# Compression projection of the sparse-attention mixer: full-precision operands in place of the high/low split, with matching changes to weight loading and row selection

A Trainium2 kernel in Tile, reviewed for correctness before it was run.

## The reference

~~~python
import math
import numpy as np
import jax
import jax.numpy as jnp
from jax import lax
D_MODEL = 1024
BATCH = 1
SEQ = 256
DEPTH = 2
HEAD_DIM = 64
N_MIXERS = 4
GROUP_WIDTH = D_MODEL // N_MIXERS
N_HEADS = GROUP_WIDTH // HEAD_DIM
ROPE_THETA = 10000.0
EPS = 1e-6
Q_BLOCK = 128
NEG_INF = -1e30
NSA_CMP_LEN = 32
NSA_CMP_STRIDE = 16
NSA_SLC_LEN = 64
NSA_TOP_N = 16
NSA_WINDOW = 512
NSA_FORCED_LOCAL = 2
DIFF_HALF = HEAD_DIM // 2
MLSTM_CHUNK = 64
MLSTM_CONV = 4
DILATED_PATTERNS = ((128, 1), (512, 4), (2048, 16))
DILATED_PAD = 2048
D_FF = ((8 * D_MODEL + 3 * 256 - 1) // (3 * 256)) * 256
IN_SPLITS = (
    GROUP_WIDTH,
    HEAD_DIM, HEAD_DIM,
    HEAD_DIM, HEAD_DIM,
    HEAD_DIM, HEAD_DIM,
    3 * N_HEADS,
    GROUP_WIDTH, GROUP_WIDTH, GROUP_WIDTH,
    GROUP_WIDTH, GROUP_WIDTH,
    N_HEADS, N_HEADS, GROUP_WIDTH,
    GROUP_WIDTH, GROUP_WIDTH, GROUP_WIDTH,
)
D_IN = sum(IN_SPLITS)
kernel_name = 'hybrid_nsa_diff_mlstm_dilated_trunk'
def rmsnorm(x, g):
    xf = x.astype(jnp.float32)
    y = xf * lax.rsqrt(jnp.mean(xf * xf, axis=-1, keepdims=True) + EPS)
    return (y * g.astype(jnp.float32)).astype(x.dtype)
def rope_tables(seq, dim):
    inv = 1.0 / (ROPE_THETA ** (jnp.arange(0, dim, 2, dtype=jnp.float32) / dim))
    ang = jnp.arange(seq, dtype=jnp.float32)[:, None] * inv[None, :]
    return jnp.cos(ang), jnp.sin(ang)
def apply_rope(x, cos, sin):
    shape = (cos.shape[0],) + (1,) * (x.ndim - 3) + (cos.shape[1],)
    c, s = cos.reshape(shape), sin.reshape(shape)
    xf = x.astype(jnp.float32)
    half = x.shape[-1] // 2
    x1, x2 = xf[..., :half], xf[..., half:]
    return jnp.concatenate([x1 * c - x2 * s, x1 * s + x2 * c], axis=-1).astype(x.dtype)
def masked_softmax(s, mask, return_lse=False):
    s = jnp.where(mask, s.astype(jnp.float32), NEG_INF)
    m = jnp.max(s, axis=-1, keepdims=True)
    e = jnp.where(mask, jnp.exp(s - m), 0.0)
    z = jnp.sum(e, axis=-1, keepdims=True)
    z_safe = jnp.where(z > 0, z, 1.0)
    p = e / z_safe
    if return_lse:
        return p, (m + jnp.log(z_safe))[..., 0]
    return p
def sweep_query_blocks(fn, seq):
    out = lax.map(fn, jnp.arange(seq // Q_BLOCK) * Q_BLOCK)
    out = jnp.moveaxis(out, 0, 1)
    return out.reshape((out.shape[0], seq) + out.shape[3:])
def nsa_mixer(q, k_cmp, v_cmp, k_slc, v_slc, k_win, v_win, gate_pre, cmp_pos, cmp_w, cos, sin):
    bsz, seq = q.shape[0], q.shape[1]
    scale = HEAD_DIM ** -0.5
    t_pos = jnp.arange(seq)
    n_cmp = (seq - NSA_CMP_LEN) // NSA_CMP_STRIDE + 1
    blk_idx = np.arange(n_cmp)[:, None] * NSA_CMP_STRIDE + np.arange(NSA_CMP_LEN)[None, :]
    def compress(t, pos_emb, w):
        blocks = t[:, blk_idx] + pos_emb
        return blocks.reshape(bsz, n_cmp, NSA_CMP_LEN * HEAD_DIM) @ w
    kc = compress(k_cmp, cmp_pos[0], cmp_w[0])
    vc = compress(v_cmp, cmp_pos[1], cmp_w[1])
    cmp_end = jnp.arange(n_cmp) * NSA_CMP_STRIDE + NSA_CMP_LEN - 1
    cmp_mask = cmp_end[None, :] <= t_pos[:, None]
    p_cmp = masked_softmax(jnp.einsum('bshd,bnd->bhsn', q, kc) * scale, cmp_mask)
    o_cmp = jnp.einsum('bhsn,bnd->bshd', p_cmp.astype(vc.dtype), vc)
    n_slc = seq // NSA_SLC_LEN
    top_n = min(NSA_TOP_N, n_slc)
    ratio_s, ratio_c = NSA_SLC_LEN // NSA_CMP_STRIDE, NSA_CMP_LEN // NSA_CMP_STRIDE
    jj = np.arange(n_slc)[:, None, None]
    src = ratio_s * jj - np.arange(ratio_s)[None, :, None] - np.arange(ratio_c)[None, None, :]
    ok = (src >= 0) & (src < n_cmp)
    cmp_to_slc = np.zeros((n_cmp, n_slc), np.float32)
    np.add.at(cmp_to_slc, (np.where(ok, src, 0), np.broadcast_to(jj, src.shape)), ok.astype(np.float32))
    importance = jnp.einsum('bhsn,nj->bsj', p_cmp, jnp.asarray(cmp_to_slc))
    blk = jnp.arange(n_slc)[None, :]
    cur = (t_pos // NSA_SLC_LEN)[:, None]
    forced = (blk == 0) | ((blk <= cur) & (blk > cur - NSA_FORCED_LOCAL))
    score = jnp.where(blk > cur, -1.0e6, jnp.where(forced, 1.0e6, importance))
    _, sel_idx = lax.top_k(score, top_n)
    sel_valid = sel_idx <= cur[None]
    q_rot = apply_rope(q, cos, sin)
    ks = apply_rope(k_slc, cos, sin).reshape(bsz, n_slc, NSA_SLC_LEN, HEAD_DIM)
    vs = v_slc.reshape(bsz, n_slc, NSA_SLC_LEN, HEAD_DIM)
    pad = ((0, 0), (NSA_WINDOW, 0), (0, 0))
    kw = jnp.pad(apply_rope(k_win, cos, sin), pad)
    vw = jnp.pad(v_win, pad)
    b_idx = jnp.arange(bsz)[:, None, None]
    n_sel_keys = top_n * NSA_SLC_LEN
    def block(s0):
        qb = lax.dynamic_slice_in_dim(q_rot, s0, Q_BLOCK, axis=1)
        tq = s0 + jnp.arange(Q_BLOCK)
        idx = lax.dynamic_slice_in_dim(sel_idx, s0, Q_BLOCK, axis=1)
        valid = lax.dynamic_slice_in_dim(sel_valid, s0, Q_BLOCK, axis=1)
        kg = ks[b_idx, idx].reshape(bsz, Q_BLOCK, n_sel_keys, HEAD_DIM)
        vg = vs[b_idx, idx].reshape(bsz, Q_BLOCK, n_sel_keys, HEAD_DIM)
        kpos = (idx[..., None] * NSA_SLC_LEN + jnp.arange(NSA_SLC_LEN)).reshape(bsz, Q_BLOCK, n_sel_keys)
        kvalid = jnp.repeat(valid, NSA_SLC_LEN, axis=-1) & (kpos <= tq[None, :, None])
        p = masked_softmax(jnp.einsum('bqhd,bqkd->bhqk', qb, kg) * scale, kvalid[:, None])
        o_slc = jnp.einsum('bhqk,bqkd->bqhd', p.astype(vg.dtype), vg)
        kwb = lax.dynamic_slice_in_dim(kw, s0, NSA_WINDOW + Q_BLOCK, axis=1)
        vwb = lax.dynamic_slice_in_dim(vw, s0, NSA_WINDOW + Q_BLOCK, axis=1)
        wpos = s0 - NSA_WINDOW + jnp.arange(NSA_WINDOW + Q_BLOCK)
        wmask = (wpos[None, :] <= tq[:, None]) & (wpos[None, :] > tq[:, None] - NSA_WINDOW) & (wpos[None, :] >= 0)
        p = masked_softmax(jnp.einsum('bqhd,bkd->bhqk', qb, kwb) * scale, wmask)
        o_win = jnp.einsum('bhqk,bkd->bqhd', p.astype(vwb.dtype), vwb)
        return jnp.stack([o_slc, o_win], axis=2)
    o_sw = sweep_query_blocks(block, seq)
    g = jax.nn.sigmoid(gate_pre.astype(jnp.float32)).reshape(bsz, seq, 3, N_HEADS, 1).astype(q.dtype)
    o = g[:, :, 0] * o_cmp + g[:, :, 1] * o_sw[:, :, 0] + g[:, :, 2] * o_sw[:, :, 1]
    return o.reshape(bsz, seq, GROUP_WIDTH)
def diff_mixer(q, k, v, lam_vecs, sub_g, lam_init, cos, sin):
    bsz, seq = q.shape[0], q.shape[1]
    q = apply_rope(q, cos, sin)
    k = apply_rope(k, cos, sin)
    lv = lam_vecs.astype(jnp.float32)
    lam = jnp.exp(jnp.sum(lv[0] * lv[1])) - jnp.exp(jnp.sum(lv[2] * lv[3])) + lam_init
    scale = DIFF_HALF ** -0.5
    kpos = jnp.arange(seq)
    def block(s0):
        qb = lax.dynamic_slice_in_dim(q, s0, Q_BLOCK, axis=1)
        tq = s0 + jnp.arange(Q_BLOCK)
        s = jnp.einsum('bqhcd,bkhcd->bhcqk', qb, k) * scale
        p = masked_softmax(s, kpos[None, :] <= tq[:, None])
        a = p[:, :, 0] - lam * p[:, :, 1]
        return jnp.einsum('bhqk,bkhd->bqhd', a.astype(v.dtype), v)
    o = sweep_query_blocks(block, seq)
    o = rmsnorm(o, sub_g) * (1.0 - lam_init)
    return o.reshape(bsz, seq, GROUP_WIDTH)
def mlstm_mixer(u, v, i_pre, f_pre, o_pre, conv_w, conv_b, wq, wk, gate_b, head_g):
    bsz, seq = u.shape[0], u.shape[1]
    f32 = jnp.float32
    uc = lax.conv_general_dilated(u, conv_w[:, None, :], window_strides=(1,),
                                  padding=[(MLSTM_CONV - 1, 0)],
                                  dimension_numbers=('NWC', 'WIO', 'NWC'),
                                  feature_group_count=GROUP_WIDTH) + conv_b
    uc = jax.nn.silu(uc).reshape(bsz, seq, N_HEADS, HEAD_DIM)
    q = jnp.einsum('bshd,hde->bhse', uc, wq).astype(f32)
    k = jnp.einsum('bshd,hde->bhse', uc, wk).astype(f32) * (HEAD_DIM ** -0.5)
    vv = v.reshape(bsz, seq, N_HEADS, HEAD_DIM).transpose(0, 2, 1, 3).astype(f32)
    gb = gate_b.astype(f32)
    ig = (i_pre.astype(f32) + gb[0]).transpose(0, 2, 1)
    lf = jax.nn.log_sigmoid(f_pre.astype(f32) + gb[1]).transpose(0, 2, 1)
    nc, L = seq // MLSTM_CHUNK, MLSTM_CHUNK
    q = q.reshape(bsz, N_HEADS, nc, L, HEAD_DIM)
    k = k.reshape(bsz, N_HEADS, nc, L, HEAD_DIM)
    vv = vv.reshape(bsz, N_HEADS, nc, L, HEAD_DIM)
    ig = ig.reshape(bsz, N_HEADS, nc, L)
    b = jnp.cumsum(lf.reshape(bsz, N_HEADS, nc, L), axis=-1)
    causal = jnp.tril(jnp.ones((L, L), dtype=bool))
    dmat = jnp.where(causal, b[..., :, None] - b[..., None, :] + ig[..., None, :], NEG_INF)
    a = b[..., -1]
    g_end = a[..., None] - b + ig
    m_loc = jnp.max(g_end, axis=-1)
    w_end = jnp.exp(g_end - m_loc[..., None])
    c_loc = jnp.einsum('bhcl,bhclv,bhclk->bhcvk', w_end, vv, k)
    n_loc = jnp.einsum('bhcl,bhclk->bhck', w_end, k)
    def step(carry, xs):
        c_st, n_st, m_st = carry
        a_c, m_l, c_l, n_l = xs
        m_new = jnp.maximum(a_c + m_st, m_l)
        decay = jnp.exp(a_c + m_st - m_new)
        fresh = jnp.exp(m_l - m_new)
        c_new = decay[..., None, None] * c_st + fresh[..., None, None] * c_l
        n_new = decay[..., None] * n_st + fresh[..., None] * n_l
        return (c_new, n_new, m_new), (c_st, n_st, m_st)
    init = (jnp.zeros((bsz, N_HEADS, HEAD_DIM, HEAD_DIM), f32),
            jnp.zeros((bsz, N_HEADS, HEAD_DIM), f32),
            jnp.zeros((bsz, N_HEADS), f32))
    xs = (jnp.moveaxis(a, 2, 0), jnp.moveaxis(m_loc, 2, 0),
          jnp.moveaxis(c_loc, 2, 0), jnp.moveaxis(n_loc, 2, 0))
    _, (c_in, n_in, m_in) = lax.scan(step, init, xs)
    c_in = jnp.moveaxis(c_in, 0, 2)
    n_in = jnp.moveaxis(n_in, 0, 2)
    m_in = jnp.moveaxis(m_in, 0, 2)
    inter = b + m_in[..., None]
    m_t = jnp.maximum(inter, jnp.max(dmat, axis=-1))
    e_inter = jnp.exp(inter - m_t)
    s_qk = jnp.einsum('bhctd,bhcsd->bhcts', q, k) * jnp.exp(dmat - m_t[..., None])
    num = (e_inter[..., None] * jnp.einsum('bhcvk,bhctk->bhctv', c_in, q)
           + jnp.einsum('bhcts,bhcsv->bhctv', s_qk, vv))
    den = e_inter * jnp.einsum('bhck,bhctk->bhct', n_in, q) + jnp.sum(s_qk, axis=-1)
    h = num / jnp.maximum(jnp.abs(den), jnp.exp(-m_t))[..., None]
    h = h.reshape(bsz, N_HEADS, seq, HEAD_DIM).transpose(0, 2, 1, 3)
    h = rmsnorm(h, head_g.reshape(N_HEADS, HEAD_DIM))
    h = h * jax.nn.sigmoid(o_pre.astype(f32)).reshape(bsz, seq, N_HEADS, HEAD_DIM)
    return h.reshape(bsz, seq, GROUP_WIDTH).astype(u.dtype)
def dilated_mixer(q, k, v, cos, sin):
    bsz, seq = q.shape[0], q.shape[1]
    q = apply_rope(q, cos, sin)
    k = apply_rope(k, cos, sin)
    pad = ((0, 0), (DILATED_PAD, 0), (0, 0), (0, 0))
    kp, vp = jnp.pad(k, pad), jnp.pad(v, pad)
    scale = HEAD_DIM ** -0.5
    def block(s0):
        qb = lax.dynamic_slice_in_dim(q, s0, Q_BLOCK, axis=1)
        tq = s0 + jnp.arange(Q_BLOCK)
        kseg = lax.dynamic_slice_in_dim(kp, s0, DILATED_PAD + Q_BLOCK, axis=1)
        vseg = lax.dynamic_slice_in_dim(vp, s0, DILATED_PAD + Q_BLOCK, axis=1)
        outs, lses = [], []
        for window, dil in DILATED_PATTERNS:
            n_keys = window // dil + 1
            rel = np.arange(Q_BLOCK)[:, None] + DILATED_PAD - np.arange(n_keys)[None, :] * dil
            kg, vg = kseg[:, rel], vseg[:, rel]
            kpos = tq[:, None] - jnp.arange(n_keys)[None, :] * dil
            s = jnp.einsum('bqhd,bqjhd->bhqj', qb, kg) * scale
            p, lse = masked_softmax(s, kpos >= 0, return_lse=True)
            outs.append(jnp.einsum('bhqj,bqjhd->bqhd', p.astype(vg.dtype), vg))
            lses.append(jnp.transpose(lse, (0, 2, 1)))
        alpha = jax.nn.softmax(jnp.stack(lses, axis=0), axis=0)
        return jnp.einsum('gbqh,gbqhd->bqhd', alpha.astype(q.dtype), jnp.stack(outs, axis=0))
    o = sweep_query_blocks(block, seq)
    return o.reshape(bsz, seq, GROUP_WIDTH)
def setup_inputs(seed: int = 0) -> dict:
    key = jax.random.key(seed)
    k = jax.random.split(key, 20)
    f32 = jnp.float32
    def normal(kk, shape, scale):
        return jax.random.normal(kk, shape, f32) * scale
    def gain(kk, shape):
        return 1.0 + 0.02 * jax.random.normal(kk, shape, f32)
    forget_bias = jnp.linspace(3.0, 6.0, N_HEADS, dtype=f32)
    mlstm_gate_b = jnp.stack([normal(k[10], (DEPTH, N_HEADS), 0.1),
                              forget_bias + normal(k[11], (DEPTH, N_HEADS), 0.1)], axis=1)
    return {
        'x': normal(k[0], (BATCH, SEQ, D_MODEL), 1.0),
        'norm_mix': gain(k[1], (DEPTH, D_MODEL)),
        'w_in': normal(k[2], (DEPTH, D_MODEL, D_IN), D_MODEL ** -0.5),
        'nsa_cmp_pos': normal(k[3], (DEPTH, 2, NSA_CMP_LEN, HEAD_DIM), 0.1),
        'nsa_cmp_w': normal(k[4], (DEPTH, 2, NSA_CMP_LEN * HEAD_DIM, HEAD_DIM), (NSA_CMP_LEN * HEAD_DIM) ** -0.5),
        'diff_lambda': normal(k[5], (DEPTH, 4, DIFF_HALF), 0.1),
        'diff_norm': gain(k[6], (DEPTH, HEAD_DIM)),
        'mlstm_conv_w': normal(k[7], (DEPTH, MLSTM_CONV, GROUP_WIDTH), MLSTM_CONV ** -0.5),
        'mlstm_conv_b': normal(k[8], (DEPTH, GROUP_WIDTH), 0.02),
        'mlstm_wq': normal(k[9], (DEPTH, N_HEADS, HEAD_DIM, HEAD_DIM), HEAD_DIM ** -0.5),
        'mlstm_wk': normal(k[12], (DEPTH, N_HEADS, HEAD_DIM, HEAD_DIM), HEAD_DIM ** -0.5),
        'mlstm_gate_b': mlstm_gate_b,
        'mlstm_norm': gain(k[13], (DEPTH, GROUP_WIDTH)),
        'w_out': normal(k[14], (DEPTH, D_MODEL, D_MODEL), D_MODEL ** -0.5),
        'norm_ffn': gain(k[15], (DEPTH, D_MODEL)),
        'w_gate': normal(k[16], (DEPTH, D_MODEL, D_FF), D_MODEL ** -0.5),
        'w_up': normal(k[17], (DEPTH, D_MODEL, D_FF), D_MODEL ** -0.5),
        'w_down': normal(k[18], (DEPTH, D_FF, D_MODEL), D_FF ** -0.5),
        'norm_final': gain(k[19], (D_MODEL,)),
    }
def reference(x, norm_mix, w_in, nsa_cmp_pos, nsa_cmp_w, diff_lambda, diff_norm,
              mlstm_conv_w, mlstm_conv_b, mlstm_wq, mlstm_wk, mlstm_gate_b, mlstm_norm,
              w_out, norm_ffn, w_gate, w_up, w_down, norm_final):
    bsz, seq, _ = x.shape
    cos64, sin64 = rope_tables(seq, HEAD_DIM)
    cos32, sin32 = rope_tables(seq, DIFF_HALF)
    offsets = [int(o) for o in np.cumsum(IN_SPLITS)[:-1]]
    def heads(t):
        return t.reshape(bsz, seq, N_HEADS, HEAD_DIM)
    for layer in range(DEPTH):
        h = rmsnorm(x, norm_mix[layer])
        z = h @ w_in[layer]
        (a_q, a_kc, a_vc, a_ks, a_vs, a_kw, a_vw, a_g,
         b_q, b_k, b_v, c_u, c_v, c_i, c_f, c_o, d_q, d_k, d_v) = jnp.split(z, offsets, axis=-1)
        o_a = nsa_mixer(heads(a_q), a_kc, a_vc, a_ks, a_vs, a_kw, a_vw, a_g,
                        nsa_cmp_pos[layer], nsa_cmp_w[layer], cos64, sin64)
        lam_init = 0.8 - 0.6 * math.exp(-0.3 * layer)
        o_b = diff_mixer(b_q.reshape(bsz, seq, N_HEADS, 2, DIFF_HALF),
                         b_k.reshape(bsz, seq, N_HEADS, 2, DIFF_HALF), heads(b_v),
                         diff_lambda[layer], diff_norm[layer], lam_init, cos32, sin32)
        o_c = mlstm_mixer(c_u, c_v, c_i, c_f, c_o, mlstm_conv_w[layer], mlstm_conv_b[layer],
                          mlstm_wq[layer], mlstm_wk[layer], mlstm_gate_b[layer], mlstm_norm[layer])
        o_d = dilated_mixer(heads(d_q), heads(d_k), heads(d_v), cos64, sin64)
        x = x + jnp.concatenate([o_a, o_b, o_c, o_d], axis=-1) @ w_out[layer]
        h = rmsnorm(x, norm_ffn[layer])
        x = x + (jax.nn.silu(h @ w_gate[layer]) * (h @ w_up[layer])) @ w_down[layer]
    return rmsnorm(x, norm_final)
_drawn_inputs = setup_inputs
def setup_inputs(seed=0):
    import zlib
    import numpy as np
    out = dict(_drawn_inputs(seed))
    spreads = {}
    factors = {'diff_norm': 4.89,
     'mlstm_conv_b': 4.437,
     'mlstm_norm': 7.387,
     'norm_ffn': 2.781,
     'norm_final': 7.98,
     'nsa_cmp_pos': 3.115}
    for name, (base, spread) in spreads.items():
        noise = np.random.default_rng([zlib.crc32(name.encode()), seed]).standard_normal(out[name].shape)
        drawn = base * np.exp(spread * noise) if base else spread * noise
        out[name] = jnp.asarray(drawn.astype(out[name].dtype))
    for name, factor in factors.items():
        out[name] = (out[name] * factor).astype(out[name].dtype)
    return out
~~~

## The kernel before

This version passed the check below.

Parts that the change does not touch are left out, as marked.

~~~python
import math
from contextlib import ExitStack
import numpy as np
import concourse.bass as bass
import concourse.tile as tile
from concourse import mybir
from concourse._compat import with_exitstack
F32 = mybir.dt.float32
F32R = mybir.dt.float32r
BF = mybir.dt.bfloat16
AF = mybir.ActivationFunctionType
OP = mybir.AluOpType
AX = mybir.AxisListType
PSUM = bass.MemoryType.PSUM
P = 128
SEQ = 256
D = 1024
NH = 4
HD = 64
KB = D // P
D_IN = 2964
D_FF = 2816
NFB = D_FF // P
DEPTH = 2
EPS = 1e-6
WARM = 11
SHIFT = 8
PAD = 8
MID0 = 2
TAIL = 2
# ... lines 31 to 33 left out
QB = 7
NS = 6
PB = 4
NCMP = 15
NEG = -1e30
ORDER = [
# ... lines 40 to 52 left out
_SRC = dict(aq=(0, 256), kc=(256, 64), vc=(320, 64), ks=(384, 64), vs=(448, 64), kw=(512, 64), vw=(576, 64),
            ag=(640, 12), bq=(652, 256), bk=(908, 256), bv=(1164, 256), cu=(1420, 256), cv=(1676, 256),
            ci=(1932, 4), cf=(1936, 4), co=(1940, 256), dq=(2196, 256), dk=(2452, 256), dv=(2708, 256))
_ORDER = ['aq', 'ks', 'kw', 'kc', 'vc', 'vs', 'vw', 'ag', 'ci', 'cf', 'cu', 'cv', 'co',
          'bq', 'bk', 'dq', 'dk', 'bv', 'dv']
COL = {}
# ... lines 59 to 62 left out
CHUNKS = [(0, 512)] + [(COL[n], w) for n, w in (('vs', 404), ('cv', 512), ('bq', 512), ('dq', 512), ('bv', 512))]
ROT = {COL['bq']: (16, 16), COL['dq']: (8, 32)}
FSEG = [(0, 256)] + [(256 + 512 * i, 512) for i in range(5)]
GORD = [0, 2, 1, 3]
_KC = dict(cos64=128, sin64=128, cadd=30, c01=30, bdk=2, bd60=4, selk=30, selv=256, cos32=64, sin32=64, mdiag=128,
           moff=128)
KOFF = {}
# ... lines 70 to 73 left out
KCOLS = _c
KEARLY = KOFF['cos32']
_KB = dict(ident=128, causal=256, mdil=256, causalT=128)
BOFF = {}
# ... lines 78 to 81 left out
BCOLS = _c
@with_exitstack
def trunk(ctx, tc, xt, w_in, w_out, w_gu, w_dn, gains, gfin, cmpw, chan, rowp, ident_d, kf, kb, out):
    nc = tc.nc
    V, S, G, T = nc.vector, nc.scalar, nc.gpsimd, nc.tensor
    const = ctx.enter_context(tc.tile_pool(name="const", bufs=1))
    par = ctx.enter_context(tc.tile_pool(name="par", bufs=1))
    wp = ctx.enter_context(tc.tile_pool(name="wp", bufs=2))
    work = ctx.enter_context(tc.tile_pool(name="work", bufs=1))
    sm = ctx.enter_context(tc.tile_pool(name="sm", bufs=2))
    ps = ctx.enter_context(tc.tile_pool(name="ps", bufs=1, space=PSUM))
    def mmbank(name):
        return ps.tile([P, 512], F32, name=name, tag="mm", bufs=4)
    def aux(name):
        return ps.tile([P, 512], F32, name=name, tag="aux", bufs=3)
    def pvbank(name):
        return ps.tile([P, 512], F32, name=name, tag="pv", bufs=1)
    def acc4(name, n=4):
        return [(mmbank if i < 4 else aux)(f"{name}{i}") for i in range(n)]
    xr = const.tile([P, KB, SEQ], F32, name="xr")
    ident = const.tile([P, P], F32, name="ident")
    kft = const.tile([P, KCOLS], F32, name="kft")
    kbt = const.tile([P, BCOLS], BF, name="kbt")
    gain = const.tile([P, DEPTH, 2, KB], F32, name="gain")
    nc.sync.dma_start(gain, gains)
    def kc(n, rows=P):
        return kft[0:rows, KOFF[n]:KOFF[n] + _KC[n]]
    def kbc(n):
        return kbt[:, BOFF[n]:BOFF[n] + _KB[n]]
    bigp = ctx.enter_context(tc.tile_pool(name="bigp", bufs=1))
# ... lines 112 to 116 left out
    def q512(name, dt=F32):
        return work.tile([P, 2, SEQ], dt, name=name, tag="q512", bufs=QB)
    def w512(name):
        return work.tile([P, 512], F32, name=name, tag="w512", bufs=4)
    def w256(name):
        return work.tile([P, NH, HD], F32, name=name, tag="w256", bufs=4)
    def halves(name):
        return [work.tile([P, 2, SEQ], F32R, name=name + str(i), tag="oT", bufs=8) for i in range(2)]
    wz = work.tile([P, 512], BF, name="wz", tag="split", bufs=2)
# ... lines 126 to 129 left out
    tz = const.tile([P, 1], BF, name="tz")
    S.activation(tz, wz[:, 0:1], AF.Tanh)
    ones = const.tile([P, P], F32, name="ones")
    V.memset(ones, 1.0)
    nhalf = const.tile([P, 8], F32, name="nhalf")
    V.memset(nhalf, -0.5)
    uT = const.tile([P, 2, 260], F32, name="uT")
    G.memset(uT[:, :, 0:3], 0.0)
    v1c = const.tile([P, 2, NH, HD + 1], F32, name="v1c")
    v1d = const.tile([P, 2, NH, HD + 1], F32, name="v1d")
    for v in (v1c, v1d):
        G.memset(v[:, :, :, HD:HD + 1], 1.0)
    csp = const.tile([P, 2, P], F32, name="csp")
    G.memset(csp, 0.0)
    def bcast(ap):
        return ap.partition_broadcast(P)
    def load_positions(l):
        d = {'ch': par.tile([P, 554], F32, name="chan")}
        nc.sync.dma_start(d['ch'][:, 0:32], chan[l, :, 0:32])
        d['posr'] = d['ch'][:, 0:32].rearrange("p (q m c) -> p q m c", q=8, m=2)
        return d
    def load_params(l, d):
        ch = d['ch']
        nc.sync.dma_start(ch[:, 32:], chan[l, :, 32:])
        d['conv'] = ch[:, 32:42].rearrange("p (b j) -> p b j", b=2)
        d['wqk'] = ch[:, 42:554].rearrange("p (i b n) -> p i b n", i=2, b=2)
        rw = par.tile([P, 456], F32, name="rowp")
        nc.sync.dma_start(rw, bcast(rowp[l]))
        d['gateb'] = rw[:, 0:8]
        d['mnorm'] = rw[:, 8:264]
# ... lines 160 to 162 left out
        lp = par.tile([P, 2, 32], F32, name="lp")
        ls = par.tile([P, 2], F32, name="ls")
        V.tensor_tensor(out=lp, in0=d['lamv'][:, 0:4:2, :], in1=d['lamv'][:, 1:4:2, :], op=OP.mult)
        V.tensor_reduce(out=ls, in_=lp, op=OP.add, axis=AX.X)
        le = par.tile([P, 2], F32, name="le")
        S.activation(le, ls, AF.Exp)
        d['nlam'] = par.tile([P, 1], F32, name="nlam")
        V.scalar_tensor_tensor(out=d['nlam'], in0=le[:, 1:2], scalar=-lam_init, in1=le[:, 0:1],
                               op0=OP.add, op1=OP.subtract)
        d['subg'] = par.tile([P, HD], F32, name="subg")
        V.tensor_scalar(d['subg'], d['dnorm'], 1.0 - lam_init, None, op0=OP.mult)
        d['hgh'] = par.tile([P, 256], F32, name="hgh")
        V.tensor_scalar(d['hgh'], d['mnorm'], 0.5, None, op0=OP.mult)
    def weight_unit(src, parts=1, each=None):
        n = src.shape[-1]
        raw = wp.tile([P, 1024], F32, name="wraw", bufs=4)
        hi = wp.tile([P, 1024], F32R, name="whi", bufs=4)
        lo = wp.tile([P, 1024], F32R, name="wlo", bufs=4)
        for i in range(parts):
            c = slice(i * n // parts, (i + 1) * n // parts)
            if each:
                each(i)
            nc.sync.dma_start(raw[:, c], src[:, c])
            S.activation(hi[:, c], raw[:, c], AF.Copy)
            V.tensor_tensor(out=lo[:, c], in0=raw[:, c], in1=hi[:, c].bitcast(F32), op=OP.subtract)
        return hi, lo
    def product(acc, xh, xl, wh, wl, first, last):
        T.matmul(acc, xh, wh, start=first, stop=False)
        T.matmul(acc, xh, wl, start=False, stop=False)
        T.matmul(acc, xl, wh, start=False, stop=last)
    def product_T(acc, wh, wl, x2, first, last):
        xh, xl = x2 if isinstance(x2, tuple) else (x2[:, 0], x2[:, 1])
        if acc.shape[-1] == 2 * SEQ:
            T.matmul(acc, wh, x2.rearrange("p a t -> p (a t)"), start=first, stop=False)
            T.matmul(acc[:, 0:SEQ], wl, xh, start=False, stop=last)
        else:
            product(acc, wh, wl, xh, xl, first, last)
    def rstd_of(ms, shape, name, eps=None):
        e = sm.tile([P] + shape, F32, name=name + "e")
        r = sm.tile([P] + shape, F32, name=name)
# ... lines 203 to 217 left out
    class Norm:
        def __init__(self, g, moving):
            self.g = g
            hl = shifted(work.tile([P, KB * 2 * SEQ + SHIFT], F32R, name="hT", bufs=1), KB, moving)
# ... lines 222 to 226 left out
        def block(self, k):
            h, lw = self.xT[k]
            S.activation(h, xr[:, k], AF.Copy, scale=self.g[:, k:k + 1])
            V.scalar_tensor_tensor(out=lw, in0=xr[:, k], scalar=self.g[:, k:k + 1], in1=h.bitcast(F32),
                                   op0=OP.mult, op1=OP.subtract)
        def squares(self, p):
            sq = work.tile([P, 2, SEQ], F32, name="sq", bufs=2)
# ... lines 234 to 240 left out
        def factors(self):
# ... lines 242 to 244 left out
            ms = sm.tile([P, 2], F32, name="ms")
# ... lines 246 to 248 left out
        def along(self):
            dg = w256("dg").rearrange("p a b -> p (a b)")
            for t in range(2):
                V.tensor_scalar(dg[:, t * P:(t + 1) * P], ident, self.rs[t], None, op0=OP.mult)
            pb = aux("rsb")
            T.matmul(pb[:, 0:SEQ], ones, dg, start=True, stop=True)
            self.rsb = work.tile([P, SEQ], F32, name="rsb")
            V.tensor_copy(self.rsb, pb[:, 0:SEQ])
    def rope(zsrc, n, hd, t, dst, twice=(), row=None):
        c = kc('cos64' if hd == 32 else 'cos32').rearrange("p (t d) -> p t d", t=2)[:, t, :]
        s = kc('sin64' if hd == 32 else 'sin32').rearrange("p (t d) -> p t d", t=2)[:, t, :]
        w = 2 * hd
        t2 = w512("rope2")[:, :n * w].rearrange("p (n w) -> p n w", n=n)
        def mul(out, in0, in1):
            if row is None:
                V.tensor_tensor(out=out, in0=in0, in1=in1, op=OP.mult)
            else:
                V.scalar_tensor_tensor(out=out, in0=in0, scalar=row, in1=in1, op0=OP.mult, op1=OP.mult)
        mul(dst, zsrc, c[:, None, :].to_broadcast([P, n, w]))
        mul(t2[:, :, 0:hd], zsrc[:, :, hd:w], s[:, None, 0:hd].to_broadcast([P, n, hd]))
        mul(t2[:, :, hd:w], zsrc[:, :, 0:hd], s[:, None, hd:w].to_broadcast([P, n, hd]))
        if not twice:
            V.tensor_tensor(out=dst, in0=dst, in1=t2, op=OP.add)
        for a, b, out in twice:
            bc = [P, b - a, 2, w]
            V.tensor_tensor(out=out.rearrange("p (n c w) -> p n c w", c=2, w=w),
                              in0=dst[:, a:b, None, :].to_broadcast(bc), in1=t2[:, a:b, None, :].to_broadcast(bc),
                              op=OP.add)
    def heads(ap, n):
        return ap.rearrange("p (n w) -> p n w", n=n)
    def split(shape, src, name, tag="split"):
        n = int(np.prod(shape[1:]))
        w, bufs = (256, 2) if tag == "split" else (256, 4)
        hi, lo = (work.tile([P, w], F32R, name=name, tag=tag, bufs=bufs)[0:shape[0], 0:n] for _ in range(2))
        if len(shape) == 3:
            hi, lo = (heads(a, shape[1]) for a in (hi, lo))
        S.activation(hi, src, AF.Copy)
        V.tensor_tensor(out=lo, in0=src, in1=hi.bitcast(F32), op=OP.subtract)
        return hi, lo
    def mixer_a(l, z, d):
        def zc(n, t, w):
            return z[:, t, COL[n]:COL[n] + w]
        pc = aux("cT")
        for t in range(2):
            T.transpose(pc[:, t * P:(t + 1) * P], zc('kc', t, P), ident)
        ext = w512("ext")[:, 0:288].rearrange("p (q m n) -> p q m n", q=8, m=2)
        V.tensor_copy(ext[:, :, :, 16:18], d['posr'])
        pv5 = pc[:, 0:256].rearrange("p (a q r) -> p q a r", a=16, q=8, r=2)
        for m in range(2):
            for half in range(2):
                dst, src = ext[64 * half:64 * half + 64, :, m, 0:16], pv5[64 * m:64 * m + 64, :, :, half]
                if half == m:
                    S.activation(dst, src, AF.Copy)
                else:
                    V.tensor_copy(dst, src)
        e3 = ext.rearrange("p q m n -> p q (m n)")
        es = work.tile([P, 576], F32R, name="exts").rearrange("p (q n) -> p q n", q=8)
        S.activation(es[:, :, 0:36], e3, AF.Copy)
        V.tensor_tensor(out=es[:, :, 36:72], in0=e3, in1=es[:, :, 0:36].bitcast(F32), op=OP.subtract)
        yield
        py = aux("yT")
        for u in range(2):
            wh, wl = cur['cmpw'][u]
            for i in range(4):
                p, cs = 4 * u + i, slice(i * 256, (i + 1) * 256)
                pair = [(72, wh), (36, wl)]
                for n, w in pair if p == 0 else pair[::-1]:
                    T.matmul(py[0:n, 0:256], es[:, p, 0:n], w[:, cs], start=(p == 0 and n == 72), stop=(p == 7 and n == 72))
        yield
        yk = w512("yk")[0:72, 0:256].rearrange("p (a b d) -> p a b d", a=2, b=2)
        yv = w256("yv")[0:72, 0:2]
        S.activation(yk, heads(py[0:72, 0:128], 2)[:, :, None, :].to_broadcast([72, 2, 2, HD]), AF.Copy)
        V.tensor_copy(yv, heads(py[0:72, 128:256], 2))
        pk = aux("kcs")
        selk, selv = heads(kc('selk', 72), 2), heads(kc('selv', 72), 2)
        for c in range(2):
            T.matmul(pk[:, 0:NCMP], yk[:, c].rearrange("p a d -> p (a d)"), selk[:, c], start=(c == 0), stop=(c == 1))
        for c in range(2):
            T.matmul(pk[:, 256:320], selv[:, c], yv[:, c], start=(c == 0), stop=(c == 1))
        kcb = work.tile([P, 2, NCMP], F32, name="kcb")
        V.tensor_tensor(out=kcb, in0=pk[:, None, 0:NCMP].to_broadcast([P, 2, NCMP]),
                        in1=kc('bdk')[:, :, None].to_broadcast([P, 2, NCMP]), op=OP.mult)
        vcb = heads(w512("vcb")[:, 0:256], NH)
        V.tensor_tensor(out=vcb, in0=pk[:, None, 256:320].to_broadcast([P, NH, HD]),
                        in1=kc('bd60')[:, :, None].to_broadcast([P, NH, HD]), op=OP.mult)
        vcs = split([P, NH * HD], vcb.rearrange("p h d -> p (h d)"), "vcs", "w256")
        yield
        pq = aux("qT0")
        for t in range(2):
            for b in range(2):
                T.transpose(pq[:, b * SEQ + t * P:b * SEQ + (t + 1) * P], zc('aq', t, 256)[:, b * P:(b + 1) * P], ident)
        q0 = q512("q0")
        S.activation(q0, heads(pq, 2), AF.Copy, scale=0.125)
        pcs = aux("cs")
        for t in range(2):
            for b in range(2):
                T.matmul(pcs[:, (t * 2 + b) * 30:(t * 2 + b + 1) * 30], q0[:, b, t * P:(t + 1) * P],
                         kcb.rearrange("p a n -> p (a n)"), start=True, stop=True)
        yield
        gs = par.tile([P, 2, 12], F32, name="gs")
        S.activation(gs, z[:, :, COL['ag']:COL['ag'] + 12], AF.Tanh, scale=0.5)
        V.tensor_scalar(gs, gs, 0.5, 0.5, op0=OP.mult, op1=OP.add)
        def m4(n):
            return kc(n).rearrange("p (t n) -> p t n", t=2)
        cs = csp[:, :, 0:NH * NCMP].rearrange("p t (h n) -> p t h n", h=NH)
        nm = sm.tile([P, 2, NH], F32, name="cnm")
        pcv = pcs[:, 0:120].rearrange("p (t h n) -> p t h n", t=2, h=4)
        for t in range(2):
            V.tensor_tensor(out=cs[:, t], in0=pcv[:, t], in1=m4('cadd')[:, t, None, :].to_broadcast([P, NH, NCMP]),
                            op=OP.add)
        V.tensor_reduce(out=nm, in_=cs, op=OP.max, axis=AX.X)
        V.tensor_tensor(out=cs, in0=cs, in1=nm[:, :, :, None].to_broadcast([P, 2, NH, NCMP]), op=OP.subtract)
        S.activation(cs, cs, AF.Exp)
        for t in range(2):
            V.tensor_tensor(out=cs[:, t], in0=cs[:, t], in1=m4('c01')[:, t, None, :].to_broadcast([P, NH, NCMP]),
                            op=OP.mult)
        zz = sm.tile([P, 2, NH], F32, name="czz")
        V.tensor_reduce(out=zz, in_=cs, op=OP.add, axis=AX.X)
        V.tensor_scalar(zz, zz, 1e-30, None, op0=OP.max)
        V.reciprocal(out=zz, in_=zz)
        V.tensor_tensor(out=zz, in0=zz, in1=gs[:, :, 0:4], op=OP.mult)
        V.tensor_tensor(out=cs, in0=cs, in1=zz[:, :, :, None].to_broadcast([P, 2, NH, NCMP]), op=OP.mult)
        yield
        pct = aux("csT")
# ... lines 373 to 376 left out
        for b in range(2):
            c = slice(b * P, (b + 1) * P)
            product(pco[:, b * SEQ:(b + 1) * SEQ], vcs[0][:, c], vcs[1][:, c], *cTs, True, True)
        oc = q512("oc")
        S.activation(oc, heads(pco, 2), AF.Copy)
        yield
        pr = [aux("qTr") for _ in range(2)]
        pkk = aux("kTr")
        for t in range(2):
            ra = w512("ra")[:, 0:384]
            qd = w512("qd")
            kd = w256("kd").rearrange("p a b -> p (a b)")
            rope(heads(z[:, t, COL['aq']:COL['aq'] + 384], 6), 6, 32, t, heads(ra, 6), ((0, 4, qd), (4, 6, kd)))
            for h in range(NH):
# ... lines 391 to 398 left out
        for i in range(2):
            p3 = heads(pr[i], 2)
            S.activation(qs[i], p3, AF.Copy, scale=0.125)
            V.scalar_tensor_tensor(out=qs[i][64:P], in0=p3[64:P], scalar=0.125, in1=qs[i][64:P].bitcast(F32),
                                   op0=OP.mult, op1=OP.subtract)
        k4 = pkk.rearrange("p (s m k) -> p s m k", s=2, m=2)
        S.activation(kh, k4, AF.Copy)
        V.tensor_tensor(out=kl, in0=k4, in1=kh.bitcast(F32), op=OP.subtract)
        return qs, kh, kl, gs, oc
    def mixer_a2(l, z, d):
        qs, kh, kl, gs, oc = cur['Z']
        def zc(n, t, w):
            return z[:, t, COL[n]:COL[n] + w]
        vv = work.tile([P, 576], F32R, name="exts")[:, 0:512].rearrange("p (s m c d) -> p s m c d", s=2, m=2, c=2)
        zv = z[:, :, COL['vs']:COL['vs'] + P].rearrange("p s (m d) -> p s m d", m=2)
        S.activation(vv[:, :, :, 0], zv, AF.Copy)
        V.tensor_tensor(out=vv[:, :, :, 1], in0=zv, in1=vv[:, :, :, 0].bitcast(F32), op=OP.subtract)
        hi, lo = halves("oT")
        g4 = gs[:, :, 4:12].rearrange("p t (m b r) -> p t r b m", m=2, b=2)
        for t in range(2):
            ns = t + 1
            tt = slice(t * P, (t + 1) * P)
            po = heads(pvbank("oa"), 4)
            for r in range(2):
                pm, slot = t4()
                pm = pm.rearrange("p (b m k) -> p b m k", b=2, m=2)
                zs = sm.tile([P, 2, 2], F32, name="zsa")
                nma = sm.tile([P, 2, 2], F32, name="nma")
# ... lines 427 to 444 left out
                for b in range(2):
                    for m in range(2):
                        S.activation(pm[:, b, m, 0:ns * P], pm[:, b, m, 0:ns * P], AF.Copy, scale=zs[:, b, m:m + 1])
                for s in range(ns):
                    pt = aux("pTa")
# ... lines 450 to 453 left out
                    if s == ns - 1:
                        free.append(slot)
                    p4 = pt.rearrange("p (b m k) -> p b m k", b=2, m=2)
                    ph, pl = (work.tile([P, 2, 2, P], F32R, name="pTa", bufs=PB) for _ in range(2))
                    S.activation(ph, p4, AF.Copy)
                    V.tensor_tensor(out=pl, in0=p4, in1=ph.bitcast(F32), op=OP.subtract)
                    for m in range(2):
                        first, last = s == 0 and m == 0, s == ns - 1 and m == 1
                        v = vv[:, s, m].rearrange("p c d -> p (c d)")
                        pair = [(P, ph[:, :, m]), (HD, pl[:, :, m])]
                        for n, w in pair if first else pair[::-1]:
                            T.matmul(po[0:n, 2 * r:2 * r + 2], v[:, 0:n], w, start=first and n == P, stop=last and n == P)
                    yield
            for r in range(2):
                a = oc[64 * r:64 * r + 64, :, tt]
                for c in range(2):
                    V.tensor_tensor(out=a, in0=po[64 * c:64 * c + 64, 2 * r:2 * r + 2], in1=a, op=OP.add)
            S.activation(hi[:, :, tt], oc[:, :, tt], AF.Copy)
            V.tensor_tensor(out=lo[:, :, tt], in0=oc[:, :, tt], in1=hi[:, :, tt].bitcast(F32), op=OP.subtract)
        return hi, lo
    def mixer_c(l, z, d, o):
        ci = COL['ci']
        gt = sm.tile([P, 2, 8], F32, name="gt")
        V.tensor_tensor(out=gt, in0=z[:, :, ci:ci + 8], in1=d['gateb'][:, None, :].to_broadcast([P, 2, 8]), op=OP.add)
        fa = sm.tile([P, 2, NH], F32, name="fa")
        S.activation(fa, gt[:, :, 4:8], AF.Abs)
        S.activation(fa, fa, AF.Exp, scale=-1.0)
        w = sm.tile([P, 2, NH], F32, name="lw")
# ... lines 482 to 484 left out
        w2 = sm.tile([P, 2, NH], F32, name="lw2")
        V.tensor_tensor(out=w2, in0=w, in1=w, op=OP.mult)
        pl = sm.tile([P, 2, NH], F32, name="lpl")
# ... lines 488 to 491 left out
        lf = sm.tile([P, 2, NH], F32, name="lf")
# ... lines 493 to 513 left out
        gm = sm.tile([P, 2, 8], F32, name="gm")
        V.tensor_copy(gm, pb[:, 0:16].rearrange("p (t n) -> p t n", t=2))
        yield
        emt = sm.tile([P, 2, NH], F32, name="emt")
# ... lines 518 to 578 left out
        for t in range(2):
# ... lines 580 to 591 left out
            den = sm.tile([P, NH], F32, name="den")
# ... lines 593 to 596 left out
            V.tensor_tensor(out=hh, in0=p4[:, :, 0:HD], in1=den[:, :, None].to_broadcast([P, NH, HD]), op=OP.mult)
            sq = w256("hsq")
            S.activation(sq, hh, AF.Square, scale=0.125)
            ms = sm.tile([P, NH], F32, name="hms")
            V.tensor_reduce(out=ms, in_=sq, op=OP.add, axis=AX.X)
            rr = rstd_of(ms, [NH], "hrs")
            G.tensor_tensor(out=hh, in0=hh, in1=heads(og[:, t], 4), op=OP.mult)
            G.tensor_tensor(out=heads(o[:, t], 4), in0=hh, in1=rr[:, :, None].to_broadcast([P, NH, HD]),
                            op=OP.mult)
            yield
    def qk_T(z, col, scale, tag):
# ... lines 608 to 616 left out
        kT = q512("kT" + tag)
        S.activation(qT, heads(pq, 2), AF.Copy, scale=scale)
        S.activation(kT, heads(pk, 2), AF.Copy)
        return qT, kT
    def mixer_b(l, z, d, o):
        qT, kT = yield from qk_T(z, COL['bq'], 32.0 ** -0.5, "b")
        yield
        for t in range(2):
# ... lines 625 to 627 left out
            z0 = sm.tile([P, 2, 2], F32, name="zb0")
            for i in range(2):
                z1 = sm.tile([P, 2], F32, name="zb1")
                nmb = sm.tile([P, 2, 2], F32, name="nmb")
# ... lines 632 to 634 left out
                for b in range(2):
                    for c, sc in enumerate(scs):
                        q = slice(32 * (2 * i + c), 32 * (2 * i + c) + 32)
                        T.matmul(sc[:, b], qT[q, b, t * P:(t + 1) * P], kT[q, b, 0:n], start=b == 0, stop=False)
                for sc in scs:
# ... lines 640 to 647 left out
                for b in range(2):
                    V.scalar_tensor_tensor(out=am[:, 2 * b + i, 0:n], in0=pmb[:, 1, b, 0:n], scalar=z1[:, b:b + 1],
                                           in1=pmb[:, 0, b, 0:n], op0=OP.mult, op1=OP.add)
                free.append(tmp)
                yield
            aT, tmp = t4()
            aT = aT.rearrange("p (s h k) -> p s h k", s=2, h=NH)
            for s in range(t + 1):
                pt = aux("aT")
                for h in range(NH):
                    T.transpose(pt[:, h * P:(h + 1) * P], am[:, h, s * P:(s + 1) * P], ident)
                S.activation(aT[:, s], heads(pt, 4), AF.Copy)
                if s == t:
                    free.append(slot)
                yield
            po = pvbank("ob")
            for h in range(NH):
                for s in range(t + 1):
                    T.matmul(po[:, h * HD:(h + 1) * HD], aT[:, s, h, :],
                             z[:, s, COL['bv'] + h * HD:COL['bv'] + (h + 1) * HD], start=(s == 0), stop=(s == t))
            free.append(tmp)
            p4 = heads(po[:, 0:256], 4)
            sq = w256("bsq")
            S.activation(sq, p4, AF.Square, scale=0.125)
            ob = w256("ob")
            V.tensor_tensor(out=ob, in0=p4, in1=d['subg'][:, None, :].to_broadcast([P, NH, HD]), op=OP.mult)
            ms = sm.tile([P, NH], F32, name="bms")
            V.tensor_reduce(out=ms, in_=sq, op=OP.add, axis=AX.X)
            zq = sm.tile([P, NH], F32, name="zq")
            z0f = z0.rearrange("p b i -> p (b i)")
            V.scalar_tensor_tensor(out=zq, in0=z0f, scalar=EPS, in1=z0f, op0=OP.mult, op1=OP.mult)
            rr = rstd_of(ms, [NH], "brs", zq)
            G.tensor_tensor(out=heads(o[:, t], 4), in0=ob, in1=rr[:, :, None].to_broadcast([P, NH, HD]),
                            op=OP.mult)
            yield
    def mixer_d(l, z, d, o):
        qT, kT = yield from qk_T(z, COL['dq'], 0.125, "d")
        yield
        for t in range(2):
# ... lines 687 to 689 left out
            nmd = sm.tile([P, 2, 2], F32, name="nmd")
            scs = [heads(aux("sd")[:, 0:2 * n], 2) for _ in range(2)]
            for b in range(2):
                for r, sc in enumerate(scs):
                    q = slice(64 * r, 64 * r + 64)
                    T.matmul(sc[:, b], qT[q, b, t * P:(t + 1) * P], kT[q, b, 0:n], start=b == 0, stop=False)
            for sc in scs:
                T.matmul(sc, kbc('ident'), heads(kbc('causal'), 2) if t == 0 else
                         kbc('mdil')[:, None, :].to_broadcast([P, 2, n]), start=False, stop=True)
            for r, sc in enumerate(scs):
                V.tensor_reduce(out=nmd[:, r], in_=sc, op=OP.max, axis=AX.X, negate=True)
# ... lines 701 to 705 left out
            for s in range(t + 1):
                pt = aux("dT")
                for h in range(NH):
                    T.transpose(pt[:, h * P:(h + 1) * P], pm[:, h, s * P:(s + 1) * P], ident)
                mul = kc('mdiag' if s == t else 'moff')
                V.tensor_tensor(out=dT[:, s], in0=heads(pt, 4), in1=mul[:, None, :].to_broadcast([P, NH, P]), op=OP.mult)
                if s == t:
                    free.append(slot)
                yield
            G.tensor_copy(v1d[:, t, :, 0:HD], heads(z[:, t, COL['dv']:COL['dv'] + 256], 4))
            po = pvbank("od")
            for h in range(NH):
                for s in range(t + 1):
                    T.matmul(po[:, h * 65:(h + 1) * 65], dT[:, s, h, :], v1d[:, s, h, :], start=(s == 0), stop=(s == t))
            free.append(tmp)
            p4 = heads(po[:, 0:260], 4)
            rz = sm.tile([P, NH], F32, name="rzd")
            V.reciprocal(out=rz, in_=p4[:, :, HD])
            V.tensor_tensor(out=heads(o[:, t], 4), in0=p4[:, :, 0:HD],
                            in1=rz[:, :, None].to_broadcast([P, NH, HD]), op=OP.mult)
            yield
    selrow = const.tile([P, NH, P], F32R, name="selrow")
    negm = const.tile([P, 384], F32R, name="negm")
    def load_consts():
        nc.sync.dma_start(kft[:, KEARLY:], kf[:, KEARLY:])
        for a in (selrow.rearrange("p h n -> p (h n)"), negm):
            V.tensor_scalar(a, ident[:, 0:1].to_broadcast([P, a.shape[1]]), 0.0, None, op0=OP.mult)
        for r in (0, 32):
            V.tensor_copy(selrow[r:r + 4], ident[r:r + 4, r:r + 4, None].to_broadcast([4, NH, P]))
    d = None
    for l in range(DEPTH):
        if l == 0:
            nrm = Norm(gain[:, 0, 0], False)
            work.tile([P, PAD], F32, name="pad")
        cur['big'] = bigp.tile([P, 2 * D_IN + NS * 1024], F32, name="zbig", tag="big")
        z = cur['big'][:, 0:2 * D_IN].rearrange("p (t c) -> p t c", t=2)
        oT = [None] * 4
        def finish(i, o):
            pt = aux("oT")
            for t in range(2):
                for b in range(2):
                    T.transpose(pt[:, b * SEQ + t * P:b * SEQ + (t + 1) * P], o[:, t, b * P:(b + 1) * P], ident)
            hi, lo = oT[i] = halves("oT")
            S.activation(hi, heads(pt, 2), AF.Copy)
            V.tensor_tensor(out=lo, in0=heads(pt, 2), in1=hi.bitcast(F32), op=OP.subtract)
        def group(f):
            o = work.tile([P, 2, 256], F32, name="o", bufs=2)
            yield from f(l, z, d, o)
            return o
        fs = dict(Z=lambda: mixer_a(l, z, d), A=lambda: mixer_a2(l, z, d), C=lambda: group(mixer_c),
                  B=lambda: group(mixer_b), D=lambda: group(mixer_d))
        gens = {}
        def emit(steps):
            for token in steps.split():
                n = token[0]
                if n == 'w':
                    cur['cmpw'] = [weight_unit(cmpw[l, :, u * 1024:(u + 1) * 1024]) for u in range(2)]
                    continue
                if n == 'p':
                    load_params(l, d)
                    load_consts()
                    continue
                if n in 'acbd':
                    finish('acbd'.index(n), cur[n.upper()])
                    continue
                if n not in gens:
                    gens[n] = fs[n]()
                for _ in range(int(token[1:] or 1)):
                    try:
                        next(gens[n])
                    except StopIteration as r:
                        cur[n] = r.value
                        if n == 'A':
                            oT[0] = r.value
        def first_x(k):
            nc.sync.dma_start(xr[:, k], xt[:, k * SEQ:(k + 1) * SEQ])
            nrm.block(k)
        def columns(src, w, accs, xT, ahead=None, mid=None, steps=()):
            units = []
            for u in range(KB // 2):
                us = src[:, u * 2 * w:(u + 1) * 2 * w]
                if ahead is first_x:
                    units.append(weight_unit(us, 2, lambda i, u=u: first_x(2 * u + i)))
                    continue
                if ahead:
                    ahead(u)
                units.append(weight_unit(us))
            for u in range(KB // 2):
                wh, wl = units[u]
                for k in range(2):
                    kk = 2 * u + k
                    cs = slice(k * w, (k + 1) * w)
                    for t in range(2):
                        xh, xl = (a[:, t * P:(t + 1) * P] for a in xT[kk])
                        product(accs[t], xh, xl, wh[:, cs], wl[:, cs], kk == 0, kk == KB - 1)
                if mid and u == mid[0]:
                    mid[1]()
                if u < len(steps) - 1:
# ... lines 804 to 807 left out
        def columns_T(src, pairs, x2, mid=()):
            accs = parts_of(pairs)
            for u in range(KB // 2):
                wh, wl = weight_unit(src[:, u * 1024:(u + 1) * 1024])
                for k in range(2):
                    kk = 2 * u + k
                    for j in range(4):
                        cs = slice(k * 512 + j * P, k * 512 + (j + 1) * P)
                        acc, first, last = accs[j]
                        product_T(acc, wh[:, cs], wl[:, cs], x2[kk], kk == 0 and first, kk == KB - 1 and last)
                for v, f in mid:
                    if v == u:
                        f()
        def wide_T(src, x2, nblk, name, norm, full=False):
# ... lines 822 to 827 left out
            def step(kk, m, w):
                cs = slice(m * P, (m + 1) * P)
                acc, first, last = accs[m]
                product_T(acc, w[0][:, cs], w[1][:, cs], x2(kk), kk == 0 and first, kk == nblk - 1 and last)
            tail = nblk - TAIL
            for kk in range(tail):
                w = weight_unit(src[:, kk * D:(kk + 1) * D])
                for m in range(KB):
                    step(kk, m, w)
                yield
            ws = [weight_unit(src[:, kk * D:(kk + 1) * D]) for kk in range(tail, nblk)]
            nrm = norm()
            for p in range(KB // 2):
# ... lines 841 to 860 left out
        def to_z(c):
            c0, w = CHUNKS[c]
            for t in range(2):
# ... lines 864 to 867 left out
                else:
                    S.activation(dst, zacc[c][t], AF.Copy, scale=nrm.rs[t])
        def rest_x(u):
            nonlocal d
            if u == 1:
                nc.sync.dma_start(ident, ident_d)
                d = load_positions(0)
                for p in range(KB // 2):
# ... lines 876 to 879 left out
        def rest_par(u):
            if u == 3:
                nc.sync.dma_start(kft[:, :KEARLY], kf[:, :KEARLY])
                nc.sync.dma_start(kbt, kb)
        for c, (c0, w) in enumerate(CHUNKS):
            zacc.append([mmbank(f"zp{t}")[:, 0:w] for t in range(2)])
            columns(w_in[l, :, 8 * c0:8 * (c0 + w)], w, zacc[c], nrm.xT,
                    None if l else {0: first_x, 1: rest_x, 2: rest_par}.get(c),
                    (MID0, first_z) if l == 0 and c == 1 else (MID1, nrm.factors) if c == 0 and l else None,
                    ORDER[l][c].split('|'))
            if l or c:
# ... lines 891 to 895 left out
        def wide(src, opair, nblk, name, rows):
# ... lines 897 to 903 left out
            for kk in range(tail):
                w = weight_unit(src[:, kk * D:(kk + 1) * D])
                for a in accs:
                    step(kk, a, w)
            ws = [weight_unit(src[:, kk * D:(kk + 1) * D]) for kk in range(tail, nblk)]
            for a in accs:
                for kk in range(tail, nblk):
# ... lines 911 to 918 left out
        else:
            gf = work.tile([P, D], F32, name="gfin", tag="hT", bufs=1)
            nc.sync.dma_start(gf, bcast(gfin[0]))
        gT = shifted(bigp.tile([P, NFB * 2 * SEQ + SHIFT], F32R, name="gT", tag="big"), NFB, l + 1 < DEPTH)
        def taken(b, out=None):
# ... lines 924 to 996 left out
    for t in range(2):
        ms = sm.tile([P, 3], F32, name="msfin")
        V.memset(ms, 0.0)
        ys = []
        for h in range(2):
            hs = slice(h * 512, (h + 1) * 512)
            sq = work.tile([P, 2, SEQ], F32, name="sq", bufs=2).rearrange("p a b -> p (a b)")
# ... lines 1004 to 1010 left out
        e = sm.tile([P, 1], F32, name="efin")
# ... lines 1012 to 1014 left out
        r = sm.tile([P, 1], F32, name="rfin")
# ... lines 1016 to 1020 left out
def _consts():
# ... lines 1022 to 1047 left out
    for m, n in enumerate(('selk', 'selv')):
# ... lines 1049 to 1052 left out
        e = np.tile(e[:, :, None], (2, 1, NH if m else 1, 1)).reshape(72, 2, -1)
# ... lines 1054 to 1057 left out
    kb[:, BOFF['causal']:BOFF['causal'] + 256] = np.tile(tm, (1, 2))
# ... lines 1059 to 1101 left out
_ARGS = ['xt', 'w_in', 'w_out', 'w_gu', 'w_dn', 'gains', 'gfin', 'cmpw', 'chan', 'rowp', 'ident', 'kf', 'kb']
def kernel(**inputs):
# ... lines 1104 to 1108 left out
    for n in _ARGS:
        arrays[f"in_{n}_dram"] = a[n]
        args.append(nc.dram_tensor(f"in_{n}_dram", a[n].shape, mybir.dt.from_np(a[n].dtype), kind="ExternalInput").ap())
    args.append(nc.dram_tensor("out_0_dram", (SEQ, D), F32, kind="ExternalOutput").ap())
# ... lines 1113 to 1117 left out
~~~

## The change

The compressed-key and compressed-value projection in `mixer_a` used a high/low split of both the blocks and the weights, stacked as 72 output rows. This version multiplies the fp32 blocks `e3` directly by the fp32 weights, with one matmul per `p` into 36 rows. The `w` step now only loads two raw weight tiles and skips the ScalarE and VectorE split work. The selection matmuls after it use the first 36 rows of `selk` and `selv`.

~~~diff
--- before.py
+++ after.py
@@ -301,27 +301,21 @@
                     S.activation(dst, src, AF.Copy)
                 else:
                     V.tensor_copy(dst, src)
         e3 = ext.rearrange("p q m n -> p q (m n)")
-        es = work.tile([P, 576], F32R, name="exts").rearrange("p (q n) -> p q n", q=8)
-        S.activation(es[:, :, 0:36], e3, AF.Copy)
-        V.tensor_tensor(out=es[:, :, 36:72], in0=e3, in1=es[:, :, 0:36].bitcast(F32), op=OP.subtract)
         yield
         py = aux("yT")
         for u in range(2):
-            wh, wl = cur['cmpw'][u]
             for i in range(4):
-                p, cs = 4 * u + i, slice(i * 256, (i + 1) * 256)
-                pair = [(72, wh), (36, wl)]
-                for n, w in pair if p == 0 else pair[::-1]:
-                    T.matmul(py[0:n, 0:256], es[:, p, 0:n], w[:, cs], start=(p == 0 and n == 72), stop=(p == 7 and n == 72))
+                p = 4 * u + i
+                T.matmul(py[0:36, 0:256], e3[:, p], cur['cmpw'][u][:, i * 256:(i + 1) * 256], start=(p == 0), stop=(p == 7))
         yield
-        yk = w512("yk")[0:72, 0:256].rearrange("p (a b d) -> p a b d", a=2, b=2)
-        yv = w256("yv")[0:72, 0:2]
-        S.activation(yk, heads(py[0:72, 0:128], 2)[:, :, None, :].to_broadcast([72, 2, 2, HD]), AF.Copy)
-        V.tensor_copy(yv, heads(py[0:72, 128:256], 2))
+        yk = w512("yk")[0:36, 0:256].rearrange("p (a b d) -> p a b d", a=2, b=2)
+        yv = w256("yv")[0:36, 0:2]
+        S.activation(yk, heads(py[0:36, 0:128], 2)[:, :, None, :].to_broadcast([36, 2, 2, HD]), AF.Copy)
+        V.tensor_copy(yv, heads(py[0:36, 128:256], 2))
         pk = aux("kcs")
-        selk, selv = heads(kc('selk', 72), 2), heads(kc('selv', 72), 2)
+        selk, selv = heads(kc('selk', 36), 2), heads(kc('selv', 36), 2)
         for c in range(2):
             T.matmul(pk[:, 0:NCMP], yk[:, c].rearrange("p a d -> p (a d)"), selk[:, c], start=(c == 0), stop=(c == 1))
         for c in range(2):
             T.matmul(pk[:, 256:320], selv[:, c], yv[:, c], start=(c == 0), stop=(c == 1))
@@ -758,9 +752,13 @@
         def emit(steps):
             for token in steps.split():
                 n = token[0]
                 if n == 'w':
-                    cur['cmpw'] = [weight_unit(cmpw[l, :, u * 1024:(u + 1) * 1024]) for u in range(2)]
+                    cur['cmpw'] = []
+                    for u in range(2):
+                        raw = wp.tile([P, 1024], F32, name="wraw", bufs=4)
+                        nc.sync.dma_start(raw, cmpw[l, :, u * 1024:(u + 1) * 1024])
+                        cur['cmpw'].append(raw)
                     continue
                 if n == 'p':
                     load_params(l, d)
                     load_consts()
~~~

## The check

The check is the build for the chip, then a run in the instruction-level simulator with its race detector on. The run must end, and the outputs must be finite and agree with the reference within bounds. The ways it can end:

A. it passes
B. a data race: two accesses to the same memory (SBUF, PSUM or DRAM) that nothing orders, a PSUM bank conflict among them
C. a semaphore race: a wait that different increments can meet, or an increment or clear that is not ordered with a wait and can change what the wait sees
D. deadlock or hang: instructions wait on each other for ever, whether the build finds the cycle, the simulator stops, or the run times out
E. NaN or inf turns up in an output or on the way
F. wrong values: finite, but they differ from the reference by more than the check allows
G. a read of memory that was never written or still holds another tile's data, or an access out of bounds
H. the build refuses the kernel: no space, an operand or instruction that the hardware rules do not allow, or a check of the builder such as low-precision accumulation
I. the chip stops the program with an error

## The review, before the run

**Weight slots (highest risk).** The two `cmpw` tiles now live in tag `wraw` (`bufs=4`) from the `w` step until the `yT` matmuls. Previously `wraw` was released as soon as `hi` and `lo` were written.
- Count per tag: each `weight_unit` makes one `wraw`, one `whi` and one `wlo`. In the old version the two `cmpw` units held two of four `whi` and two of four `wlo` slots over this same interval.
- `wraw` now sees the same sequence of allocations, with the `cmpw` pair released by the same matmul block. Every other `wraw` tile is released by its own split, earlier than the `whi` tile that goes with it.
- Pressure on `whi` and `wlo` falls. If the old order could be scheduled, `wraw` likely adds no cycle: at least two slots keep rotating, and the split that releases them reads nothing from `mixer_a`.
- The new allocation repeats the name, shape, dtype and `bufs` of the one in `weight_unit`, so it needs no extra SBUF.

**`ext` lifetime.** The matmuls read `e3` directly, so the `w512` slot stays held past the `yield` until the last of eight matmuls. It used to be free after the split.
- `w512` has four slots. Before `yT` this mixer holds only `ext`. A `rope2` tile issued between the steps is held only from its multiplies to its adds and can use the other three.
- For a deadlock, the `cmpw` load would have to wait on a rope that found all four slots taken. Nothing shown holds the other three that long. `ORDER` is not shown, so this is the place that deserves the least trust.

**Ordering.** `nc.sync.dma_start(raw, ...)` writes the weights and `T.matmul(py[0:36, 0:256], e3[:, p], ...)` reads them. Both are accesses to pool tiles, so the dependency and the later slot reuse are tracked. The copies into `ext` on ScalarE and VectorE are ordered the same way.

**Uninitialised reads.** `ext` is 8·2·18 = 288 columns. The `m`/`half` loops fill 0:16 on both partition halves, and `d['posr']` fills 16:18. Every column of `e3[:, p]` is written. `raw` is written whole, 1024 columns. `py[0:36, 0:256]` is written whole, and the readers take only rows 0:36 and columns 0:128 and 128:256. Rows 36:72 are no longer read anywhere.

**PSUM.** One accumulation group has `start` at `p == 0` and `stop` at `p == 7`, over eight matmuls with the same output. It is 256 fp32 columns, inside one 2 KiB bank. The Trainium skill's PSUM page says the first matmul of a group clears the written bits and later ones add, which fits. ScalarE and VectorE both read this bank, but same-bank accesses within a tile are serialised, as before.

**Operands.** Stationary is [128, 36] fp32, moving is [128, 256] fp32. The kernel already runs a 256-column fp32 matmul in `along`. The DMA stays fp32 to fp32 from the same slice of `cmpw`, so there is no cast. `yk[:, c]` is [36, 128] against `selk[:, c]` [36, 15]. `selv[:, c]` is [36, 128] against `yv[:, c]` [36, 64]. The contraction sizes agree and all start at partition 0.

**Selection rows.** Old rows 0:36 held hi·(wh+wl) and rows 36:72 held lo·wh; the selection added the two. The constants come from `np.tile(e[:, :, None], (2, 1, NH if m else 1, 1)).reshape(72, 2, -1)`. Tiling axis 0 by two makes rows 0:36 exactly `e` and rows 36:72 its copy. Using 36 rows therefore selects each block once, with no factor of two and no dropped half.

**Numerics.** The old result approximated the fp32 product and omitted lo·wl. Plain fp32 is at least as accurate.

**Leftovers.** `exts` is now used only by `mixer_a2`, with the same shape, and the columns 0:512 that it uses there are all written before they are read. The only visible reader of `cur['cmpw']` is the changed loop, which indexes it as a single tile. `u` is local to `emit` and collides with nothing there.

Chances: A 93%, B 1%, C 0.5%, D 2%, E 0.5%, F 1%, G 1%, H 1%, I 0%.

Forecast: A.

## The result

The version passed the check. It also gave the right result on a Trainium2 chip.

## Which parts matter

Each of these was run through the same check:

- the change without its part at lines 305 to 307 (from `es = work.tile([P, 576], F32R, name="exts").rearrange("p (q n) -> p q `) of the kernel before: passed the check

## Why

The check passed, and the version also gave the right result on a chip. The arguments below are from the code. The separate run covers only one part of the change.

**Selection rows.** The old matmuls put hi·wh plus hi·wl in rows 0:36 of `py` and lo·wh in rows 36:72, and the selection added the two bands. The constants are built with `np.tile(e[:, :, None], (2, 1, NH if m else 1, 1)).reshape(72, 2, -1)`. Tiling axis 0 by two puts one whole `e` in rows 0:36, so `kc('selk', 36)` and `kc('selv', 36)` take each block once. Had the constants repeated each row next to itself, the first 36 rows would have held 18 rows twice, with finite wrong values (not run).

**Rows read against rows written.** All eight matmuls now write `py[0:36, 0:256]`. The two copies read `py[0:36, 0:128]` and `py[0:36, 128:256]`, into tiles cut to 36 rows. Leaving 72 in either copy would have read rows that no matmul of this group writes (not run).

**Accumulation.** `p = 4 * u + i` runs 0 to 7, with `start=(p == 0)` and `stop=(p == 7)`. The Trainium skill's PSUM page says the first matmul of a group clears the written bits and later ones without that flag add. Testing `i == 0` instead would have restarted at `p == 4` and lost the first half of the sum (not run).

**Weights.** `cur['cmpw'].append(raw)` stores one tile, and the reader indexes one tile: `cur['cmpw'][u][:, i * 256:(i + 1) * 256]`. In each of the two units, four 256-column slices cover the 1024 columns that its DMA fills. Both accesses are on a pool tile, so the load is ordered before the matmul without a semaphore in the source.

**Slots of `wraw`.** The pair now holds two of four `wraw` slots until the matmuls. Before, the pair held two of four `whi` and two of four `wlo` slots until the same point. Every other `wraw` tile in the code shown comes from `weight_unit` and is free once its copy to `hi` and its subtraction into `lo` are done. Two slots therefore remain for them, and the copy and subtraction that release them do not read this projection's result. With `bufs=2` on that tag the pair would have filled it, and a later weight load could have had to wait for the projection (not run).

**Life of `ext`.** The matmuls read `e3[:, p]` after the `yield`, so a `w512` slot is held longer than before. The 288 columns that `ext` uses are all written: columns 0:16 of each group by the four copies, and 16:18 by `V.tensor_copy(ext[:, :, :, 16:18], d['posr'])`. Tag `w512` has four slots, and the build and the run found no cycle.

**The separate run.** The version that kept the three `es` lines and made the rest of the change also passed. There `es` is written and not read by the matmuls. So the pass does not depend on deleting the split, and the rest of the change passes without that deletion.

**Not settled.** No other part was left out on its own. The result gives no error figures, so how the accuracy compares with the old split is unknown; only that it is within the bounds. The contents of `ORDER` are not shown, so the room left in `w512` and `wraw` is not counted step by step.

## On a chip

The chip run gave the right result, so the values are not open for that run; how fast it is there is not shown. The Trainium skill's PSUM page says that the written bits persist between kernels and that mistakes with them raise no error, which is why the comparison on the chip counts; here the group begins with a matmul that has `start` set.

## The review in hindsight

The forecast was right. Two steps decided it: reading the `np.tile` line to show that rows 0:36 are one full copy, and trading the two `wraw` slots against the `whi` and `wlo` slots that the old version held over the same span.

One sentence went further than its support: "Plain fp32 is at least as accurate." Neither the code nor a page cited there gives the accuracy of an fp32 matmul. The better ground was the kernel itself, which already passes with fp32 matmuls in the same mixer, such as the selection products on `yk` and `yv`.

The place given least trust, the longer life of `ext` in `w512`, held. The review named the hidden `ORDER` as the gap, which was fair.

## What to carry to other kernels

When a high/low split is removed, find every later stage that added the two bands together, and check from the constant builder that the rows kept are one whole copy. Match the rows written in PSUM to the rows read, and check that `start` and `stop` span the whole loop. When a raw load tile takes over from its split copies, count its slots over the new, longer life, and ask whether the other users of that tag free theirs without waiting for it.
